# A change to a kernel

A Trainium2 kernel in raw Bass. Each change is traced through the code before it is run; then its result is given, and at the end why.

## The inputs

From the reference program:

~~~python
D_MODEL = 1024
BATCH = 1
SEQ = 1024
DEPTH = 2
DEC_BATCH = 8
DEC_SEQ = 4
PAST_LEN = 2048
PAGE_SIZE = 128
HEAD_DIM = 64
A_HEADS = 4
A_KV_HEADS = 2
IDX_HEADS = 4
IDX_DIM = 64
TOPK_MAX = 256
Q_BLOCK = 128
B_HEADS = 4
B_DK = 64
B_DV = 64
C_HEADS = 4
C_PATTERNS = ((128, 1), (512, 4), (2048, 16))
C_MAX_WINDOW = 2048
D_HEADS = 4
RET_DECAY_BASE = 5.0
ROPE_BASE = 10000.0
LIN_CHUNK = 64
N_BUCKETS = 32
MAX_DISTANCE = 2048
D_FF = -(-8 * D_MODEL // (3 * 256)) * 256
EPS = 1e-6
NEG_BIG = -1e30
F_FLOOR = 1e-30
D_IN = sum(w for _, w in IN_SPLITS)
MIX_WIDTH = (A_HEADS + C_HEADS + D_HEADS) * HEAD_DIM + B_HEADS * B_DV
kernel_name = 'hymba_style_dsa_hgrn2_dilated_retention_step'
F32 = jnp.float32
_drawn_inputs = setup_inputs
def setup_inputs(seed: int = 0) -> dict:
    key = jax.random.key(seed)
    ks = jax.random.split(key, 20)
    n_pages = PAST_LEN // PAGE_SIZE
    n_used = DEC_BATCH * n_pages
    n_pool = n_used + (n_used + 3) // 4
    c_buf = min(C_MAX_WINDOW, PAST_LEN)
    nrm = lambda k, shape, s: s * jax.random.normal(k, shape, F32)
    page_table = jax.random.permutation(ks[7], n_pool)[:n_used].reshape(DEC_BATCH, n_pages).astype(jnp.int32)
    return {
        'x_prompt': nrm(ks[0], (BATCH, SEQ, D_MODEL), 1.0),
        'x_sample': nrm(ks[1], (DEC_BATCH, DEC_SEQ, D_MODEL), 1.0),
        'cache_a_kv': nrm(ks[2], (DEPTH, n_pool, PAGE_SIZE, 2, A_KV_HEADS, HEAD_DIM), 1.0),
        'cache_a_kidx': nrm(ks[3], (DEPTH, n_pool, PAGE_SIZE, IDX_DIM), 1.0),
        'cache_c_kv': nrm(ks[4], (DEPTH, DEC_BATCH, c_buf, 2, C_HEADS, HEAD_DIM), 1.0),
        'state_hgrn': nrm(ks[5], (DEPTH, DEC_BATCH, B_HEADS, B_DK, B_DV), 1.0),
        'state_ret': nrm(ks[6], (DEPTH, DEC_BATCH, D_HEADS, HEAD_DIM, HEAD_DIM), 1.0),
        'page_table': page_table,
        'norm_mix': 1.0 + nrm(ks[8], (DEPTH, D_MODEL), 0.05),
        'w_in': nrm(ks[9], (DEPTH, D_MODEL, D_IN), D_MODEL ** -0.5),
        'hgrn_lb_logits': nrm(ks[10], (DEPTH, B_HEADS * B_DK), 1.0),
        'hgrn_norm': 1.0 + nrm(ks[11], (DEPTH, B_DV), 0.05),
        'rel_bias': nrm(ks[12], (N_BUCKETS, A_HEADS + C_HEADS), 0.1),
        'w_out': nrm(ks[13], (DEPTH, MIX_WIDTH, D_MODEL), MIX_WIDTH ** -0.5),
        'norm_ffn': 1.0 + nrm(ks[14], (DEPTH, D_MODEL), 0.05),
        'w_gate': nrm(ks[15], (DEPTH, D_MODEL, D_FF), D_MODEL ** -0.5),
        'w_up': nrm(ks[16], (DEPTH, D_MODEL, D_FF), D_MODEL ** -0.5),
        'w_down': nrm(ks[17], (DEPTH, D_FF, D_MODEL), D_FF ** -0.5),
        'norm_final': 1.0 + nrm(ks[18], (D_MODEL,), 0.05),
    }
def setup_inputs(seed=0):
    import zlib
    import numpy as np
    out = dict(_drawn_inputs(seed))
    spreads = {}
    factors = {'rel_bias': 4.374}
    for name, (base, spread) in spreads.items():
        noise = np.random.default_rng([zlib.crc32(name.encode()), seed]).standard_normal(out[name].shape)
        drawn = base * np.exp(spread * noise) if base else spread * noise
        out[name] = jnp.asarray(drawn.astype(out[name].dtype))
    for name, factor in factors.items():
        out[name] = (out[name] * factor).astype(out[name].dtype)
    return out
~~~

## The kernel

This version passes the check below. Parts that the changes do not touch are left out, as marked.

~~~python
from contextlib import ExitStack
import math
import numpy as np
import concourse.bass as bass
from concourse import mybir
F32 = mybir.dt.float32
F32R = mybir.dt.float32r
BF16 = mybir.dt.bfloat16
U32 = mybir.dt.uint32
I32 = mybir.dt.int32
ALU = mybir.AluOpType
ACT = mybir.ActivationFunctionType
AX = mybir.AxisListType.X
P = 128
D = 1024
DEPTH = 2
SEQ = 1024
NB, NT = 8, 4
NS = NB * NT
TT = SEQ + NS
KR = D // P
NCH, CW = 3, TT // 3
TILES = SEQ // P
PAST, PAGE, NPAGE, POOL = 2048, 128, 16, 160
E = 64
H = 4
FF = 2816
FR = FF // P
TOPK = 256
EPS = 1e-6
NEG = -1e30
F_FLOOR = 1e-30
SW = PAST + NS
CK = 896
CW_KEYS = CK + NS
SLOT = 8 * 132
NSLOT = 4
J_A, J_B, J_CV, J_C, J_D, J_OUT, J_GU = 0, 7, 15, 17, 21, 29, 37
PART = 6
NPART, LASTR = FR // PART, FR % PART
PJ = 2 * PART + KR
NJOBS = J_GU + NPART * PJ + 2 * LASTR + KR
PROJ_JOBS = 7 + 8 + 6 + 8
_c = [0]
def _take(n):
    _c[0] += n
    return _c[0] - n
C_ONES, C_BD, C_ROT = _take(P), _take(P), _take(P)
C_LM = _take(8 * P)
C_ID = C_LM
C_QD, C_KD = _take(2 * P), _take(2 * P)
C_QDS, C_KDS = _take(2 * NT), _take(2 * NT)
C_EBD = _take(2 * 16)
C_REP = _take(P)
C_TOK = _take(NS)
C_TRI = _take(P)
C_SEQM = _take(NS)
C_NM = _take(NB)
C_BITF = _take(32)
NCONST = _c[0]
DECAYS = H * (P + NS)
LINE = 2180
XO, MIX, AQ, AV, BI, CR, CV, SC, SS, QZA, WORK = (
    0, 8448, 16896, 20064, 21252, 23556, 27780, 30084, 35332, 34308, 37412)
SQ, VAR = 8448, 16896
BR, WKEY, IQ, RELU, IQZ, IOWN, FLAGS = 0, 6336, 8448, 11616, 13664, 14176, 11616
IKB = [CR, CR + 2048, CR + 4096, BR]
NIK = len(IKB)
HALF = PAST // 2
KB = [WKEY, MIX, 14848]
SP, SPT = 10560, 12672
LOGITS = [[10560, 11584, 12608], [0, 1024, 2048]]
BIAS = [WKEY, 3072]
PTS = [[13632, 14656], [5120, 6144]]
QF, KG, TB, ATT_B, ATT_D = AQ, AQ + 2 * TT, WKEY, 12672, AQ
ZB = AQ
TW = [0, 528, 264, 128, 64, 32, 16, 8]
KT = SC
ST, SIN, VB, KTS, ATS = KT + 2048, KT + 3072, KT + 4096, KT + 6144, KT + 6400
DILB, CP, CPT, QZC = 7168, 0, 1024, 2304
CB = [AQ, AQ + 2 * CK, BI]
ROPE, DEC, DR, DV = CR, CR + 2 * TT, AQ, CV
MIXD = MIX + 6 * TT
HNH, HDH = 8448, 16896
HDL = HDH + PART * TT
WH = HDL + PART * TT
SIL = WH + NSLOT * 1024
HT = SIL + 3 * CW
INIT = 16896
SCO = [0, 384, 896, 1536, 2304, 3200]
def build(nc, xT, wjobs, gains, consts, bits_u, ropet, decays, onehot, linemask, relb, lblog, ptab,
          ikT, kT_pool, v_pool, ckT, cv, sh, sr,
          yT, akT, aikT, avP, avS, ckTo, cvP, cvS, hgP, hgS, rtP, rtS):
    ctx = ExitStack()
    with ctx:
        def sb(name, shape, dt=F32, stack=ctx):
            return stack.enter_context(nc.sbuf_tensor(name, shape, dt))
        with ExitStack() as once:
            Hn = sb("Hn", [P, KR, TT], F32, once)
            WS = sb("WS", [P, NSLOT, SLOT], F32, once)
            U = sb("U", [P, WORK], F32, once)
        HnR = sb("HnR", [P, KR, TT], F32R)
        WSR = sb("WSR", [P, NSLOT, SLOT], F32R)
        sb("U_0", [P, HNH])
        HNHR = sb("HNHR", [P, KR, TT], F32R)
        HDHR = sb("HDHR", [P, PART * TT], F32R)
        HDLR = sb("HDLR", [P, PART * TT], F32R)
        WHR = sb("WHR", [P, NSLOT, 1024], F32R)
        sb("U_1", [P, WORK - SIL])
        X = U[:, XO:XO + KR * TT].rearrange("p (r t) -> p r t", t=TT)
        CT = sb("CT", [P, NCONST])
        BITU = sb("BITU", [P, 32], U32)
        GN = sb("GN", [P, 2 * KR * DEPTH + KR + DEPTH])
        LBL = sb("LBL", [P, 2, DEPTH])
        LBS = sb("LBS", [P, DEPTH, 2])
        sm = sb("sm", [P, 160])
        smu = sb("smu", [P, 32], U32)
        dgt = sb("dgt", [P, 2, P])
        PT = sb("PT", [1, NB * NPAGE], I32)
        PS = ctx.enter_context(nc.psum_tensor("PS", [P, 8, 512], F32))
        PSF = PS[:, :, :].rearrange("p b n -> p (b n)")
        bline = nc.dram_tensor("bline", (8, LINE), F32, kind="Internal").ap()
        btile = nc.dram_tensor("btile", (8, P, SEQ), F32, kind="Internal").ap()
        bsamp = nc.dram_tensor("bsamp", (8, NT, SW), F32, kind="Internal").ap()
        xres = nc.dram_tensor("xres", (P, KR, TT), F32, kind="Internal").ap()
        bdil = nc.dram_tensor("bdil", (H, NT, CW_KEYS), F32, kind="Internal").ap()
        init_in = ctx.enter_context(nc.semaphore("init_in"))
        line_ps = ctx.enter_context(nc.semaphore("line_ps"))
        line_sb = ctx.enter_context(nc.semaphore("line_sb"))
        line_out = ctx.enter_context(nc.semaphore("line_out"))
        line_tab = ctx.enter_context(nc.semaphore("line_tab"))
        lb_step = ctx.enter_context(nc.semaphore("lb_step"))
        layer_done = ctx.enter_context(nc.semaphore("layer_done"))
        layer_go = ctx.enter_context(nc.semaphore("layer_go"))
        scrap = ctx.enter_context(nc.semaphore("scrap"))
        w_in = [ctx.enter_context(nc.semaphore(f"w_in{i}")) for i in range(NSLOT)]
        layer_sems = []
        def sem(name):
            s = ctx.enter_context(nc.semaphore(name))
            layer_sems.append(s)
            return s
        nrm_sq, nrm_sum, nrm_var, nrm_std, nrm_done = map(sem, ("nrm_sq", "nrm_sum", "nrm_var", "nrm_std", "nrm_done"))
        pj_ps, pj_ev = sem("pj_ps"), sem("pj_ev")
        out_dma, x_out, x_in = sem("out_dma"), sem("x_out"), sem("x_in")
        sc_ps, sc_relu, sc_acc = sem("sc_ps"), sem("sc_relu"), sem("sc_acc")
        iqz0, iqz = sem("iqz0"), sem("iqz")
        ik_in = [sem(f"ik_in{i}") for i in range(NB)]
        ss_ps, ss_relu, ss_wsel, ss_sum, ss_done = map(sem, ("ss_ps", "ss_relu", "ss_wsel", "ss_sum", "ss_done"))
        bi_in = [sem("bi_in0"), sem("bi_in1")]
        at_qk, at_add, at_max, at_exp, at_dg, at_tr, at_pt, at_pv, at_o = map(
            sem, ("at_qk", "at_add", "at_max", "at_exp", "at_dg", "at_tr", "at_pt", "at_pv", "at_o"))
        qz0, qz = sem("qz0"), sem("qz")
        kp_in = [sem("kp_in0"), sem("kp_in1"), sem("kp_in2")]
        vp_in = [sem("vp_in0"), sem("vp_in1"), sem("vp_in2")]
        as_k, as_qk, as_max, as_exp, as_dg, as_tr, as_pt, as_v, as_mix = map(
            sem, ("as_k", "as_qk", "as_max", "as_exp", "as_dg", "as_tr", "as_pt", "as_v", "as_mix"))
        wo_ps, wo_add = sem("wo_ps"), sem("wo_add")
        tab_in, st_in = sem("tab_in"), sem("st_in")
        g_act, g_rot, g_rotd = sem("g_act"), sem("g_rot"), sem("g_rotd")
        g_zero, g_qf, g_z, g_att, g_msk, g_msa, g_sat = map(
            sem, ("g_zero", "g_qf", "g_z", "g_att", "g_msk", "g_msa", "g_sat"))
        g_ready, g_tr, g_kn, g_kv, g_s, g_in, g_vb = map(
            sem, ("g_ready", "g_tr", "g_kn", "g_kv", "g_s", "g_in", "g_vb"))
        g_sin, g_skv, g_sst, g_o, g_sq, g_mean, g_cen, g_var, g_std, g_mix = map(
            sem, ("g_sin", "g_skv", "g_sst", "g_o", "g_sq", "g_mean", "g_cen", "g_var", "g_std", "g_mix"))
        gu_ps, gu_silu, gu_h = sem("gu_ps"), sem("gu_silu"), sem("gu_h")
        w_split, dn_ps, dn_add = sem("w_split"), sem("dn_ps"), sem("dn_add")
        sbias_in = sem("sbias_in")
        def cst(c, n):
            return CT[:, c:c + n]
        ident = cst(C_ID, P)
        def rows(base, n):
            return U[:, base:base + n * TT].rearrange("p (r t) -> p r t", t=TT)
        aq, iq, br, cr, dr = rows(AQ, 3), rows(IQ, 3), rows(BR, 6), rows(CR, 4), rows(DR, 6)
        na = U[:, AV:AV + 9 * 132].rearrange("p (i c) -> p i c", c=132)
        ncv = U[:, CV:CV + 9 * 256].rearrange("p (i c) -> p i c", c=256)
        nbi = U[:, BI:BI + 9 * 256].rearrange("p (i c) -> p i c", c=256)
        ndv = U[:, DV:DV + 9 * 256].rearrange("p (i c) -> p i c", c=256)
        mixall = rows(MIX, KR)
        mixa, mixb, mixc, mixd = (mixall[:, 2 * m:2 * m + 2, :] for m in range(4))
        kld, qed = Hn[:, 4:6, :], Hn[:, 6:8, :]
        scs = [U[:, SC + SCO[i - 2]:SC + SCO[i - 2] + (i + 1) * P] for i in range(2, TILES)]
        ss = U[0:NS, SS:SS + SW]
        def bc(ap, axis, n):
            dims = [list(q) for q in ap.ap]
            dims.insert(axis, [0, n])
            return bass.AP(ap.tensor, ap.offset, dims)
        def DG(u):
            return dgt[:, u % 2, :]
        MX, RS, RC = sm[:, 0:2], sm[:, 2:4], sm[:, 4:6]
        WQ = sm[:, 8:44].rearrange("p (i h) -> p i h", h=4)
        WCOL = sm[:, 44:45]
        CNT, NEED, CGT = sm[:, 45:52], sm[:, 52:59], sm[:, 59:66]
        GMIX, GFFN, HG = sm[:, 66:74], sm[:, 74:82], sm[:, 82:83]
        LB, OML = sm[:, 83:85], sm[:, 85:87]
        SMX, SRS, SRC = sm[:, 87:88], sm[:, 88:89], sm[:, 89:90]
        WSEL = sm[:, 96:128]
        THR, CAND, KEEP, SGN = smu[:, 0:7], smu[:, 7:14], smu[:, 14:21], smu[:, 21:28]
        THRF, CANDF = THR.bitcast(F32), CAND.bitcast(F32)
        GFIN = GN[:, 2 * KR * DEPTH:2 * KR * DEPTH + KR]
        def slot(j, n):
            return WS[:, j % NSLOT, 0:n]
        SLOT_SUM = [16 * ((NJOBS - 1 - i) // NSLOT + 1) for i in range(NSLOT)]
        def loaded(eng, L, j, more=0):
            eng.wait_ge(w_in[j % NSLOT], L * SLOT_SUM[j % NSLOT] + 16 * (j // NSLOT + 1) + more * 16)
# ... lines 206 to 219 left out
        for r in range(6):
            proj.append((J_D + r, "T", dr[:, r, :], 128))
        for r in range(2):
            proj.append((J_D + 6 + r, "N", ndv[:, :, r * P:(r + 1) * P], 128))
        PI, PA, PB, PCV, PC, PD = (range(0, 4), range(4, 7), range(7, 15), range(15, 17), range(17, 21),
                                   range(21, 29))
        PROJ_NO = {q[0]: n for n, q in enumerate(proj)}
        def ffn_place(j):
            p = min((j - J_GU) // PJ, NPART)
            return p, j - J_GU - p * PJ, PART if p < NPART else LASTR
        def job_floats(j):
            if j == J_A + 3:
                return 8 * 132
            if j < J_GU:
                return 1024
            _, i, n = ffn_place(j)
            return 1024 if i < 2 * n else n * P
        def slot_used(j):
            if j in PROJ_NO:
                return pj_ps, PROJ_NO[j] + 1
            if j < J_GU:
                return wo_ps, 3 * (j - J_OUT + 1)
            p, i, n = ffn_place(j)
            if i < 2 * n:
                return gu_ps, 3 * PART * p + 3 * (i // 2 + 1)
            return dn_ps, 3 * KR * p + 3 * (i - 2 * n) + 3
        UNITS = [(h, i) for h in range(H) for i in range(TILES)]
        GRP = [(i + 4) // 4 for _, i in UNITS]
        GT = [sum(GRP[:u]) for u in range(len(UNITS) + 1)]
        NU, NG = len(UNITS), GT[-1]
        STEPS_B = [(0, r, half) for r in range(2) for half in range(2)] + [
            (l, r, 0) for l in range(1, 8) for r in range(2)]
        STEPS_D = STEPS_B[0:4]
        NB_DVE = 12
        def att_units(k):
            at = (ATT_B, ATT_D)[k]
            return U[:, at:at + 4096].rearrange("p (r a c t) -> p r a c t", r=2, a=2, c=TILES)
        ats = U[0:NS, ATS:ATS + P].rearrange("p (h t) -> p h t", h=H)
        klt = U[:, KT:KT + 2048].rearrange("p (r c e) -> p r c e", r=2, c=TILES)
        sts = U[:, ST:ST + 1024].rearrange("p (c r e) -> p c r e", c=TILES, r=2)
        qf, kg, f0 = rows(QF, 2), rows(KG, 2), br[:, 2:4, :]
        blk = [f0]
        for l in range(1, 8):
            o = TB + 2 * sum(TW[1:l])
            blk.append(U[:, o:o + 2 * TW[l]].rearrange("p (r n) -> p r n", r=2))
        def queries(cols, l):
            if l == 0:
                return cols
            return cols.rearrange("p (n s w) -> p n s w", s=2, w=1 << (l - 1))[:, :, 1, :]
        def blocks(cols, l):
            return cols if l == 0 else cols.rearrange("p (n w) -> p n w", w=1 << (l - 1))
        block = ctx.enter_context(nc.Block())
        def pages(eng, L, pool_ap, dst, done, n, part=0):
            _, places = nc.values_load_multi_w_load_instructions(
                PT[0:1, n * NPAGE:(n + 1) * NPAGE], engines=bass.OrderedEngineSet([eng.engine]),
                min_val=0, max_val=POOL - 1)
            for p in range(NPAGE):
                o = dst + p * PAGE
                eng.dma_start(U[part:part + pool_ap.shape[1], o:o + PAGE],
                              pool_ap[bass.ds(places[p] + L * POOL, 1)].rearrange("a p n -> (a p) n")
                              ).then_inc(done, 16)
        @block.gpsimd
        def _(pool):
            with pool.Fori(0, DEPTH) as L:
                def load(j, n):
                    if j >= NSLOT:
                        pool.wait_ge(*slot_used(j - NSLOT))
                    pool.dma_start(slot(j, n), wjobs[bass.ds(L * NJOBS + j, 1), :, 0:n].rearrange(
                        "a p n -> (a p) n")).then_inc(w_in[j % NSLOT], 16)
                for j in range(NJOBS):
                    if j == J_D + 4:
                        pool.wait_ge(at_o, NU)
                        pool.memset(U[:, ATT_B:ATT_B + 4096], 0.0).then_inc(g_zero, 1)
                    load(j, job_floats(j))
                for i in range(NSLOT):
                    pool.wait_ge(w_in[i], L * SLOT_SUM[i] + SLOT_SUM[i])
                pool.sem_inc(scrap, 1)
                pool.drain().then_inc(layer_done, 1)
                pool.wait_ge(layer_go, L + 1)
                pool.sem_inc(scrap, 1)
        @block.sync
        def _(sp):
            for t, a in ((X, xT), (CT[:, :], consts), (BITU[:, :], bits_u), (GN[:, :], gains),
                         (LBL[:, :, :], lblog), (PT[:, :], ptab), (U[0:32, INIT:INIT + LINE], onehot),
                         (U[0:8, INIT + LINE:INIT + 2 * LINE], linemask),
                         (U[0:32, INIT + 2 * LINE:INIT + 2 * LINE + 8], relb)):
                sp.dma_start(t, a).then_inc(init_in, 16)
            sp.wait_ge(line_sb, 5)
            sp.dma_start(bline, U[0:8, INIT + 3 * LINE:INIT + 4 * LINE]).then_inc(line_out, 16)
            sp.wait_ge(line_out, 16)
            line = bline.tensor
            sp.dma_start(btile, bass.AP(line, 1155, [[LINE, 8], [-1, P], [1, SEQ]])).then_inc(line_tab, 16)
            sp.dma_start(bsamp[:, :, 0:PAST], bass.AP(line, 3, [[LINE, 8], [-1, NT], [1, PAST]])
                         ).then_inc(line_tab, 16)
            for n in range(NB):
                sp.dma_start(bsamp[:, :, PAST + n * NT:PAST + (n + 1) * NT],
                             bass.AP(line, PAST + 3, [[LINE, 8], [-1, NT], [1, NT]])).then_inc(line_tab, 16)
            sp.wait_ge(line_tab, 16 * 10)
            for h in range(H):
                src = bsamp[4 + h]
                sp.dma_start(bdil[h, :, 0:384].rearrange("t (j r) -> t j r", r=4),
                             src[:, 0:1536].rearrange("t (j r) -> t j r", r=16)[:, :, 0:4]).then_inc(line_tab, 16)
                sp.dma_start(bdil[h, :, 384:CW_KEYS], src[:, 1536:SW]).then_inc(line_tab, 16)
            sp.wait_ge(line_tab, 16 * 18)
            with sp.Fori(0, DEPTH) as L:
                outs = [0]
                def lay(a):
                    s = a[bass.ds(L, 1)]
                    return s.rearrange({3: "a p n -> (a p) n", 4: "a p r n -> (a p) r n"}[len(s.shape)])
                def store(dst, src):
                    sp.dma_start(dst, src).then_inc(out_dma, 16)
                    outs[0] += 1
                def bias_tile(h, at, buf, uses):
                    if h >= 2:
                        sp.wait_ge(at_add, uses + 8 * (h - 1))
                    sp.dma_start(U[:, buf + (h % 2) * SEQ:buf + (h % 2 + 1) * SEQ],
                                 btile[at]).then_inc(bi_in[h % 2], 16)
                sp.dma_start(xres, X).then_inc(x_out, 16)
                sp.dma_start(U[32:48, SS:SS + SW], bsamp[0:4].rearrange("h t s -> (h t) s")).then_inc(sbias_in, 16)
                for n in (0, 1, 2, 4, 5, 6, 3, 7):
                    if n == 3:
                        sp.wait_ge(nrm_done, 3)
                        sp.wait_ge(x_out, 16)
                    pages(sp, L, ikT, IKB[n % NIK], ik_in[n], n, n // NIK * 64)
                sp.wait_ge(pj_ev, 4 * len(PI))
                store(lay(aikT), iq[0:64, 2, :])
                store(lay(avP), na[:, 0:8, 0:P])
                store(lay(avS), na[0:NS, 8, 0:P])
                for n in (0, 2, 1):
                    if n == 1:
                        sp.wait_ge(ss_ps, 1)
                    pages(sp, L, kT_pool, KB[n], kp_in[n], n)
                sp.wait_ge(pj_ev, 4 * (PA[-1] + 1))
                store(lay(akT), aq[:, 2, :])
                sp.wait_ge(pj_ev, 4 * (PC[-1] + 1))
                store(lay(ckTo), cr[:, 2:4, :])
                store(lay(cvP), ncv[:, 0:8, :])
                store(lay(cvS), ncv[0:NS, 8, :])
                for n in range(3, NB):
                    sp.wait_ge(as_k, n - 2)
                    pages(sp, L, kT_pool, KB[n % 3], kp_in[n % 3], n)
                for n in (0, 1, 2, 4, 6):
                    if n == 0:
                        sp.wait_ge(as_k, 7)
                    elif n == 1:
                        sp.wait_ge(as_k, 8)
                    elif n > 2:
                        sp.wait_ge(as_v, n - 2)
                    pages(sp, L, v_pool, KB[n % 3], vp_in[n % 3], n)
                sp.wait_ge(as_v, 7)
                for h in range(H):
                    bias_tile(h, h, BIAS[0], 0)
                sp.wait_ge(at_o, NU)
                sp.dma_start(U[:, SIN:SIN + 1024], lay(sh)).then_inc(st_in, 16)
                sp.wait_ge(g_sst, 1)
                store(lay(hgP), U[:, ST + 7 * P:ST + 8 * P])
                store(lay(hgS), U[:, SIN:SIN + 1024])
                sp.wait_ge(g_mix, 1)
                sp.dma_start(U[64:80, DILB:DILB + CW_KEYS], bdil.rearrange("h t s -> (h t) s")).then_inc(sbias_in, 16)
                for h in range(H):
                    bias_tile(h, 4 + h, BIAS[1], NU)
                for n in range(NB):
                    if n >= 3:
                        sp.wait_ge(as_k, NB + n - 2)
                    sp.dma_start(U[:, CB[n % 3]:CB[n % 3] + 2 * CK],
                                 ckT[bass.ds(L * NB + n, 1)].rearrange("a p n -> (a p) n")).then_inc(kp_in[n % 3], 16)
                for n in range(NB):
                    if n < 3:
                        sp.wait_ge(as_k, NB + (7, 8, 8)[n])
                    else:
                        sp.wait_ge(as_v, NB + n - 2)
                    sp.dma_start(U[:, CB[n % 3]:CB[n % 3] + 2 * CK],
                                 cv[bass.ds(L * NB + n, 1)].rearrange("a p n -> (a p) n")).then_inc(vp_in[n % 3], 16)
                sp.wait_ge(out_dma, 144)
                sp.wait_ge(as_mix, 2)
                sp.dma_start(X, xres).then_inc(x_in, 16)
                sp.dma_start(U[:, ROPE:ROPE + 2 * TT], ropet).then_inc(tab_in, 16)
                sp.dma_start(U[:, DEC:DEC + DECAYS], decays).then_inc(tab_in, 16)
                sp.dma_start(U[:, SIN:SIN + 1024], lay(sr)).then_inc(st_in, 16)
                sp.wait_ge(g_sst, 2)
                store(lay(rtP), U[:, ST + 7 * P:ST + 8 * P])
                store(lay(rtS), U[:, SIN:SIN + 1024])
                sp.wait_ge(out_dma, 176)
                sp.wait_ge(layer_done, 4 * (L + 1))
                sp.sem_inc(scrap, 1)
                sp.sem_clear(range(layer_sems[0].num, layer_sems[-1].num + 1))
                sp.sem_inc(layer_go, 1)
            sp.wait_ge(nrm_done, 3)
            sp.dma_start(yT, Hn[:, :, :]).then_inc(out_dma, 16)
            sp.wait_ge(out_dma, 16)
        @block.tensor
        def _(pe):
# ... lines 412 to 417 left out
            def norm(k):
                for c in range(NCH):
                    pe.wait_ge(nrm_sq, k * NCH + c + 1)
                    for r in range(KR):
                        i = mm(PS[:, c, 0:CW], cst(C_ONES, P), U[:, SQ + r * TT + c * CW:SQ + r * TT + (c + 1) * CW],
                               start=r == 0, stop=r == KR - 1)
                    i.then_inc(nrm_sum, 1)
# ... lines 425 to 459 left out
            def score_sample():
                pe.wait_ge(sc_relu, 24)
                pe.wait_ge(iqz, 1)
                for p in range(NIK):
                    pe.wait_ge(ik_in[p], 16 * NPAGE)
                    pe.wait_ge(ik_in[p + 4], 16 * NPAGE)
                    q = U[:, IQZ + p * P:IQZ + (p + 1) * P]
                    for b in range(4):
                        mm(PS[:, b, :], q, U[:, IKB[p] + b * 512:IKB[p] + (b + 1) * 512],
                           start=p == 0, stop=p == NIK - 1)
                    i = mm(PS[:, 4, 0:NS], q, U[:, IOWN:IOWN + NS], start=p == 0, stop=p == NIK - 1)
                i.then_inc(ss_ps, 1)
                pe.wait_ge(ss_relu, 1)
                pe.wait_ge(ss_wsel, 1)
                for b in range(5):
                    w = 512 if b < 4 else NS
                    m = mm(PS[0:NS, b, 0:w], WSEL, U[:, BR + b * 512:BR + b * 512 + w],
                           start=True, stop=True)
                m.then_inc(ss_sum, 1)
            def attend(k, q_at, k_at, v_at):
                lg, pt = LOGITS[k], PTS[k]
                for s in range(-1, NU + 2):
                    if s + 1 < NU:
                        u = s + 1
                        h, i = UNITS[u]
                        n = (i + 1) * P
                        if u >= 2:
                            pe.wait_ge(at_add, k * NU + u - 1)
                        for o in range(0, n, 512):
                            w = min(512, n - o)
                            m = mm(PS[:, 2 * (u % 2) + o // 512, 0:w], q_at(h, i * P, P), k_at(h, o, w),
                                   start=True, stop=True)
                        m.then_inc(at_qk, 1)
                    if 1 <= s <= NU:
                        u = s - 1
                        h, i = UNITS[u]
                        pe.wait_ge(at_dg, k * NU + u + 1)
                        for g in range(GRP[u]):
                            G = GT[u] + g
                            if k * NG + G >= 2:
                                pe.wait_ge(at_pt, k * NG + G - 1)
                            for j in range(4 * g, min(4 * g + 4, i + 1)):
                                m = mm(PS[:, 4 + G % 2, (j % 4) * P:(j % 4 + 1) * P],
                                       U[:, lg[u % 3] + j * P:lg[u % 3] + (j + 1) * P],
                                       DG(u), start=True, stop=True)
                            m.then_inc(at_tr, 1)
                    if s >= 2:
                        u = s - 2
                        h, i = UNITS[u]
                        a = (h % 2) * 64
                        pe.wait_ge(at_pt, k * NG + GT[u + 1])
                        if k * NU + u >= 2:
                            pe.wait_ge(at_o, k * NU + u - 1)
                        for j in range(i + 1):
                            m = mm(PS[a:a + 64, 6 + u % 2, 0:P], v_at(h, j),
                                   U[:, pt[u % 2] + j * P:pt[u % 2] + (j + 1) * P], start=j == 0, stop=j == i)
                        m.then_inc(at_pv, 1)
            def sample_a():
                pe.wait_ge(pj_ev, 4 * (PC[-1] + 1))
                pe.wait_ge(qz, 1)
                for n in range(NB):
                    pe.wait_ge(kp_in[n % 3], 16 * NPAGE * (n // 3 + 1))
                    q = U[:, QZA + n * P:QZA + (n + 1) * P]
                    for b in range(4):
                        o = KB[n % 3] + b * 512
                        mm(PS[:, b, :], q, U[:, o:o + 512], start=n == 0, stop=False)
                    mm(PS[:, 4, 0:NS], q, aq[:, 2, SEQ:TT], start=n == 0, stop=False).then_inc(as_k, 1)
                pe.wait_ge(sbias_in, 16)
                pe.wait_ge(ss_done, 2)
                for b in range(5):
                    w = 512 if b < 4 else NS
                    m = mm(PS[:, b, 0:w], CT[0:48, C_REP:C_REP + P], U[0:48, SS + b * 512:SS + b * 512 + w],
                           start=False, stop=True)
                m.then_inc(as_qk, 1)
                pe.wait_ge(as_dg, 1)
                pt = SPT
                for b in range(5):
                    if b == 4:
                        pe.wait_ge(as_pt, 1)
                    for j in range(4 * b, min(4 * b + 4, 17)):
                        w = P if j < 16 else NS
                        m = mm(PS[0:w, 4 + b % 4, (j % 4) * P:(j % 4 + 1) * P],
                               U[:, SP + j * P:SP + j * P + w], DG(0), start=True, stop=True)
                    m.then_inc(as_tr, 1)
                pe.wait_ge(as_pt, 5)
                mm(PS[:, 1, 0:P], na[0:NS, 8, 0:P], U[0:NS, pt + 16 * P:pt + 17 * P], start=True, stop=False,
                   skip_group_check=True)
                for n in range(NB):
                    pe.wait_ge(vp_in[n % 3], 16 * NPAGE * (n // 3 + 1))
                    out = PS[:, 1, 0:P].rearrange("p (h t) -> p h t", h=H)[:, :, n * NT:(n + 1) * NT]
                    for j in range(NPAGE):
                        pj = U[:, pt + j * P:pt + (j + 1) * P].rearrange("p (h t) -> p h t", h=H)
                        o = KB[n % 3] + j * P
                        m = mm(out, U[:, o:o + P], pj[:, :, n * NT:(n + 1) * NT], start=False,
                               stop=j == NPAGE - 1, skip_group_check=True)
                    m.then_inc(as_v, 1)
            def sample_c():
                pe.wait_ge(at_o, 2 * NU)
                pe.wait_ge(qz, 2)
                for n in range(NB):
                    pe.wait_ge(kp_in[n % 3], 16 * NPAGE * (3, 3, 2)[n % 3] + 16 * (n // 3 + 1))
                    for hp in range(2):
                        q = U[:, QZC + hp * 1152 + n * P:QZC + hp * 1152 + (n + 1) * P]
                        o = CB[n % 3] + hp * CK
                        f = n == 0 and hp == 0
                        mm(PS[:, 0, :], q, U[:, o:o + 512], start=f, stop=False)
                        mm(PS[:, 1, 0:384], q, U[:, o + 512:o + CK], start=f, stop=False, skip_group_check=True)
                        m = mm(PS[:, 1, 384:384 + NS], q, cr[:, 2 + hp, SEQ:TT], start=False, stop=False,
                               skip_group_check=True)
                    m.then_inc(as_k, 1)
                rep = CT[64:80, C_REP:C_REP + P]
                mm(PS[:, 1, 384:384 + NS], CT[0:NS, C_REP:C_REP + P], CT[0:NS, C_SEQM:C_SEQM + NS],
                   start=False, stop=False, skip_group_check=True).then_inc(as_qk, 1)
                pe.wait_ge(as_qk, 2)
                pe.wait_ge(sbias_in, 32)
                mm(PS[:, 0, :], rep, U[64:80, DILB:DILB + 512], start=False, stop=True)
                mm(PS[:, 1, 0:384], rep, U[64:80, DILB + 512:DILB + CK], start=False, stop=True, skip_group_check=True)
                mm(PS[:, 1, 384:384 + NS], rep, U[64:80, DILB + CK:DILB + CW_KEYS], start=False, stop=True,
                   skip_group_check=True).then_inc(as_qk, 1)
                pe.wait_ge(as_dg, 2)
                pt = CPT
                for b in range(2):
                    for j in range(4 * b, 4 * b + 4):
                        w = P if j < 7 else NS
                        m = mm(PS[0:w, 4 + b, (j % 4) * P:(j % 4 + 1) * P],
                               U[:, CP + j * P:CP + j * P + w], DG(0), start=True, stop=True)
                    m.then_inc(as_tr, 1)
                pe.wait_ge(as_pt, 7)
                for hp in range(2):
                    mm(PS[:, 6 + hp, 0:64], ncv[0:NS, 8, hp * P:(hp + 1) * P],
                       U[0:NS, pt + 7 * P + hp * 64:pt + 7 * P + hp * 64 + 64], start=True, stop=False,
                       skip_group_check=True)
                for n in range(NB):
                    pe.wait_ge(vp_in[n % 3], 16 * NPAGE * (3, 3, 2)[n % 3] + 16 * (n // 3 + 1))
                    for hp in range(2):
                        out = PS[:, 6 + hp, 0:64].rearrange("p (h t) -> p h t", h=2)[:, :, n * NT:(n + 1) * NT]
                        for j in range(7):
                            pj = U[:, pt + j * P + hp * 64:pt + j * P + hp * 64 + 64].rearrange(
                                "p (h t) -> p h t", h=2)
                            o = CB[n % 3] + j * 256 + hp * P
                            m = mm(out, U[:, o:o + P], pj[:, :, n * NT:(n + 1) * NT], start=False,
                                   stop=j == 6, skip_group_check=True)
                    m.then_inc(as_v, 1)
            def project_out(L):
                pe.wait_ge(g_mix, 2)
                for m in range(KR):
                    loaded(pe, L, J_OUT + m)
                    w = slot(J_OUT + m, 1024).rearrange("p (k c) -> p k c", c=P)
                    for c in range(NCH):
                        u = 3 * m + c
                        if u >= 6:
                            pe.wait_ge(wo_add, u - 5)
# ... lines 612 to 620 left out
                def o_at(h, c):
                    a, r = (h % 2) * 64, h // 2
                    return PS[a:a + 64, 2 * r + c // 4, (c % 4) * P:(c % 4 + 1) * P]
                def keys(l, a, r):
                    return Hn[a:a + 64, 2 + r, :] if k == 1 else kg[a:a + 64, r, :]
                def quer(l, a, r):
                    return Hn[a:a + 64, r, :] if k == 1 else (br if l == 0 else qf)[a:a + 64, r, :]
                def transposes(r):
                    for c in range(TILES):
                        m = pe.transpose(PS[:, 6 + c // 4, (c % 4) * P:(c % 4 + 1) * P], kl[:, r, c * P:(c + 1) * P],
                                         ident)
                    m.then_inc(g_tr, 1)
                def values(r):
                    for c in range(TILES):
                        for a in range(2):
                            h = a + 2 * r
                            m = mm(o_at(h, c), nbd[:, c, h * 64:(h + 1) * 64], att[:, r, a, c, :],
                                   start=c % 4 == 0, stop=False, skip_group_check=True)
                def products(r):
                    for c in range(TILES):
                        for a in range(2):
                            h = a + 2 * r
                            m = mm(PS[a * 64:a * 64 + 64, 5 - r, c * 64:(c + 1) * 64],
                                   klt[:, r, c, a * 64:a * 64 + 64], nbd[:, c, h * 64:(h + 1) * 64],
                                   start=True, stop=True, skip_group_check=True)
                    m.then_inc(g_kv, 1)
# ... lines 647 to 720 left out
            def head_mean(k, src, ready, done, times):
                pe.wait_ge(*ready)
                pe.wait_ge(g_sst, k + 1)
                for r in range(2):
                    for c in range(NCH):
                        m = mm(PS[:, 3 * r + c, 0:CW], cst(C_BD, P), src[:, r, c * CW:(c + 1) * CW],
                               start=True, stop=True)
                m.then_inc(done, 1)
            def rotate():
                pe.wait_ge(pj_ev, 4 * PROJ_JOBS)
                for u in range(12):
                    r, c = divmod(u, NCH)
                    if u >= 4:
                        pe.wait_ge(g_rotd, u - 3)
                    mm(PS[:, u % 4, 0:CW], cst(C_ROT, P), dr[:, r, c * CW:(c + 1) * CW],
                       start=True, stop=True).then_inc(g_rot, 1)
            def split_products(out, w, x, n):
                for k in range(n):
                    wh, wl = w(k)
                    xh, xl = x(k)
                    mm(out, wh, xh, start=k == 0, stop=False)
                    mm(out, wh, xl, start=False, stop=False)
                    i = mm(out, wl, xh, start=False, stop=k == n - 1)
                return i
            def halves(j):
                hi = WHR[:, j % NSLOT, :]
                lo = WSR[:, j % NSLOT, 0:1024]
                return lambda k: (hi[:, k * P:(k + 1) * P], lo[:, k * P:(k + 1) * P])
            def ffn_part(f, n):
                for r in range(n):
                    jg, ju = J_GU + 2 * r, J_GU + 2 * r + 1
                    pe.wait_ge(w_split, f * PJ + 2 * r + 2)
                    for c in range(NCH):
                        t = 3 * r + c
                        if r == 0:
                            pe.wait_ge(nrm_done, NCH + c + 1)
                            pe.wait_ge(dn_add, f * (3 * KR) + (3 * KR - 3 if c == 0 else 3 * KR))
                        pe.wait_ge(gu_h, f * (3 * PART) + t + 1)
                        def x(k):
                            return HNHR[:, k, c * CW:(c + 1) * CW], HnR[:, k, c * CW:(c + 1) * CW]
                        for b, j in enumerate((jg, ju)):
                            i = split_products(PS[:, 2 * (t % 3) + b, 0:CW], halves(j), x, KR)
                        i.then_inc(gu_ps, 1)
                pe.wait_ge(gu_h, f * (3 * PART) + 3 * n + 3)
                for m in range(KR):
                    j = J_GU + 2 * n + m
                    pe.wait_ge(w_split, f * PJ + 2 * n + m + 1)
                    if m >= 2:
                        pe.wait_ge(dn_add, f * (3 * KR) + 3 * KR + 3 * (m - 1))
                    for c in range(NCH):
                        def x(k):
                            o = k * TT + c * CW
                            return HDHR[:, o:o + CW], HDLR[:, o:o + CW]
                        split_products(PS[:, 3 * (m % 2) + c, 0:CW], halves(j), x, n).then_inc(dn_ps, 1)
            with pe.Fori(0, DEPTH) as L:
                norm(0)
                pe.wait_ge(nrm_done, 3)
                project(L, PI)
                score_prompt()
                score_sample()
                pe.wait_ge(ss_done, 1)
                for group in (PA, PB, PCV, PC):
                    project(L, group)
                def qa(h, o, w):
                    a = (h // 2) * 64
                    return aq[a:a + 64, h % 2, o:o + w]
                def ka(h, o, w):
                    a = (h // 2) * 64
                    return aq[a:a + 64, 2, o:o + w]
                sample_a()
                pe.wait_ge(as_mix, 1)
                attend(0, qa, ka, lambda h, j: na[:, j, (h // 2) * 64:(h // 2) * 64 + 64])
                pe.wait_ge(at_o, NU)
                gla(0, STEPS_B)
                head_mean(0, rows(ZB, 2), (g_sq, 1), g_mean, 1)
                pe.wait_ge(g_var, 1)
                def qc(h, o, w):
                    a = (h % 2) * 64
                    return cr[a:a + 64, h // 2, o:o + w]
                def kc(h, o, w):
                    a = (h % 2) * 64
                    return cr[a:a + 64, 2 + h // 2, o:o + w]
                pe.wait_ge(g_mix, 1)
                attend(1, qc, kc, lambda h, j: ncv[:, j, h * 64:(h + 1) * 64])
                sample_c()
                pe.wait_ge(as_mix, 2)
                project(L, PD)
                rotate()
                pe.wait_ge(g_rotd, 12)
                gla(1, STEPS_D)
                head_mean(1, mixd, (g_o, 2), g_mean, 2)
                head_mean(1, Hn[:, 0:2, :], (g_sq, 2), g_mean, 3)
                project_out(L)
                norm(1)
                with pe.Fori(0, NPART) as f:
                    ffn_part(f, PART)
                ffn_part(NPART, LASTR)
                pe.drain().then_inc(layer_done, 1)
                pe.wait_ge(layer_go, L + 1)
                pe.sem_inc(scrap, 1)
            norm(0)
        @block.scalar
        def _(act):
            def copy(out, in_):
                return act.activation(out, in_, ACT.Copy)
            act.wait_ge(init_in, 9 * 16)
            act.wait_ge(line_out, 16)
            act.wait_ge(lb_step, 1)
            act.activation(sm[:, 132:136], sm[:, 132:136], ACT.Exp).then_inc(lb_step, 1)
            def norm(k):
                for c in range(NCH):
                    act.activation(U[:, SQ:SQ + KR * TT].rearrange("p (r t) -> p r t", t=TT)[:, :, c * CW:(c + 1) * CW],
                                   X[:, :, c * CW:(c + 1) * CW], ACT.Square).then_inc(nrm_sq, 1)
                for c in range(NCH):
                    act.wait_ge(nrm_var, k * NCH + c + 1)
                    v = U[:, VAR + c * CW:VAR + (c + 1) * CW]
                    act.activation(v, v, ACT.Sqrt).then_inc(nrm_std, 1)
            def project(nos):
                for n in nos:
                    j, kind, dst, nc_ = proj[n]
                    act.wait_ge(pj_ps, n + 1)
# ... lines 842 to 866 left out
            def diag_rows(base, h):
                return U[:, base + h * 32:base + h * 32 + 1056].rearrange("p (n c) -> p n c", c=132)[:, :, 0:NT]
            def sample_cols(row):
                return row[:, SEQ:TT].rearrange("p (n t) -> p n t", t=NT)
            def spread_iq():
                act.wait_ge(iqz0, 1)
                for h in range(H):
                    a = (h % 2) * 64
                    for g in range(2):
                        copy(diag_rows(IQZ + g * 4 * NT, h)[g * 64:g * 64 + 64, 0:4],
                             sample_cols(iq[:, h // 2, :])[a:a + 64, g * 4:g * 4 + 4])
                for g in range(2):
                    i = copy(U[g * 64:g * 64 + 64, IOWN:IOWN + NS], iq[0:64, 2, SEQ:TT])
                i.then_inc(iqz, 1)
# ... lines 881 to 891 left out
            def attend(k):
                lg, pt = LOGITS[k], PTS[k]
                for s in range(NU + 2):
                    if s < NU:
                        h, i = UNITS[s]
                        n = (i + 1) * P
                        act.wait_ge(at_max, k * NU + s + 1)
                        l = U[:, lg[s % 3]:lg[s % 3] + n]
                        act.activation(l, l, ACT.Exp, bias=MX[:, s % 2:s % 2 + 1],
                                       accum_out=RS[:, s % 2:s % 2 + 1]).then_inc(at_exp, 1)
                    if 1 <= s <= NU:
                        u = s - 1
                        h, i = UNITS[u]
                        if u >= 2:
                            act.wait_ge(at_pv, k * NU + u - 1)
                        for g in range(GRP[u]):
                            G = GT[u] + g
                            act.wait_ge(at_tr, k * NG + G + 1)
                            w = P * (min(4 * g + 4, i + 1) - 4 * g)
                            copy(U[:, pt[u % 2] + g * 512:pt[u % 2] + g * 512 + w], PS[:, 4 + G % 2, 0:w]
                                 ).then_inc(at_pt, 1)
                    if s >= 2:
                        u = s - 2
                        h, i = UNITS[u]
                        a = (h % 2) * 64
                        act.wait_ge(at_pv, k * NU + u + 1)
                        copy((mixa, mixc)[k][a:a + 64, h // 2, i * P:(i + 1) * P], PS[a:a + 64, 6 + u % 2, 0:P]
                             ).then_inc(at_o, 1)
            def sample(L, k):
# ... lines 921 to 936 left out
                if k == 0:
                    for n in (3, 5, 7):
                        act.wait_ge(as_v, n - 2)
                        pages(act, L, v_pool, KB[n % 3], vp_in[n % 3], n)
                act.wait_ge(as_v, NB * (k + 1))
                for h in range(H):
# ... lines 943 to 988 left out
            def gates(f, n):
                for t in range(3 * n):
                    act.wait_ge(gu_ps, f * (3 * PART) + t + 1)
                    act.activation(U[:, SIL + (t % 3) * CW:SIL + (t % 3 + 1) * CW], PS[:, 2 * (t % 3), 0:CW],
                                   ACT.Silu).then_inc(gu_silu, 1)
# ... lines 994 to 1060 left out
            def halve(hi, lo, x):
                v.tensor_copy(hi, x)
                v.drain()
                return tt(out=lo, in0=x, in1=hi.bitcast(F32), op=ALU.subtract)
# ... lines 1065 to 1165 left out
            def attend(k):
                lg, bi = LOGITS[k], BIAS[k]
                def diagonal(u):
                    v.wait_ge(at_exp, k * NU + u + 1)
                    v.reciprocal(RC[:, u % 2:u % 2 + 1], RS[:, u % 2:u % 2 + 1])
                    v.drain()
                    ts(DG(u), ident, RC[:, u % 2:u % 2 + 1], None, ALU.mult).then_inc(at_dg, 1)
                for s in range(NU + 1):
                    if s < NU:
                        h, i = UNITS[s]
                        n = (i + 1) * P
                        if i == 0:
                            v.wait_ge(bi_in[h % 2], 16 * (2 * k + h // 2 + 1))
                        v.wait_ge(at_qk, k * NU + s + 1)
                        if s >= 3:
                            v.wait_ge(at_tr, k * NG + GT[s - 2])
                        l = U[:, lg[s % 3]:lg[s % 3] + n]
                        o = 1024 * (s % 2)
                        stt(out=l, in0=PSF[:, o:o + n], scalar=E ** -0.5,
                            in1=U[:, bi + (h % 2) * SEQ + SEQ - n:bi + (h % 2) * SEQ + SEQ],
                            op0=ALU.mult, op1=ALU.add).then_inc(at_add, 1)
                        v.drain()
                        if k == 0 and i >= 2:
                            tt(out=l, in0=l, in1=scs[i - 2], op=ALU.add)
                            v.drain()
                        v.tensor_reduce(MX[:, s % 2:s % 2 + 1], l, AX, ALU.max)
                        v.drain()
                        ts(MX[:, s % 2:s % 2 + 1], MX[:, s % 2:s % 2 + 1], -1.0, None, ALU.mult).then_inc(at_max, 1)
                    if s >= 1:
                        diagonal(s - 1)
# ... lines 1196 to 1210 left out
            def add_out():
                v.wait_ge(x_in, 16)
                for m in range(KR):
                    for c in range(NCH):
                        u = 3 * m + c
                        v.wait_ge(wo_ps, u + 1)
                        xx = X[:, m, c * CW:(c + 1) * CW]
                        tt(out=xx, in0=PS[:, u % 6, 0:CW], in1=xx, op=ALU.add).then_inc(wo_add, 1)
# ... lines 1219 to 1253 left out
            def decay_b():
                v.wait_ge(g_act, 2)
                for r in range(2):
                    ts(f0[:, r, :], f0[:, r, :], OML[:, r:r + 1], LB[:, r:r + 1], ALU.mult, ALU.add)
                v.drain()
                ts(f0, f0, F_FLOOR, None, ALU.max)
# ... lines 1260 to 1262 left out
                def mask(l, rows_, groups):
                    m = CT[0:rows_, C_LM + l * P:C_LM + l * P + rows_].bitcast(I32)
                    return bc(queries(m, l), 1, groups)
                def diagonal(s, r, half):
                    v.wait_ge(g_att, s + 1)
                    v.copy_predicated(att[:, r, :, 4 * half:4 * half + 4, :],
                                      bc(bc(cst(C_ID, P).bitcast(I32), 1, 4), 1, 2),
                                      PSF[:, 1024 * (s % 3):1024 * (s % 3 + 1)].rearrange(
                                          "p (a c t) -> p a c t", a=2, c=4)).then_inc(g_msk, 1)
                def level(s, l, r):
                    cols = att[:, r].rearrange("p a c t -> p (a c) t")
                    w = 1 << (l - 1)
                    v.copy_predicated(cols.rearrange("p g (n s w) -> p g n s w", s=2, w=w)[:, :, :, 1, :],
                                      mask(l, P, 16),
                                      PSF[:, 1024 * (s % 3):1024 * (s % 3 + 1)].rearrange(
                                          "p (g n w) -> p g n w", g=16, w=w)).then_inc(g_msk, 1)
                def update(l, r):
                    w, n = 1 << (l - 1), TT if l < 3 else SEQ
                    qs, ks = (x[:, r, 0:n].rearrange("p (n s w) -> p n s w", s=2, w=w) for x in (qf, kg))
                    b = blk[l - 1][:, r, 0:n // w]
                    tt(out=qs[:, :, 1, :], in0=qs[:, :, 1, :], in1=bc(b[:, 0::2], 2, w), op=ALU.mult)
                    tt(out=ks[:, :, 0, :], in0=ks[:, :, 0, :], in1=bc(b[:, 1::2], 2, w), op=ALU.mult
                       ).then_inc(g_z, 1)
# ... lines 1286 to 1391 left out
            def split_weights(L, f, i, n):
                j = J_GU + i
                loaded(v, L, j, f * (PJ // NSLOT))
                halve(WHR[:, j % NSLOT, 0:n], WSR[:, j % NSLOT, 0:n], slot(j, n)
                      ).then_inc(w_split, 1)
# ... lines 1397 to 1458 left out
def _bucket(dist):
    max_exact = 16
    d = np.maximum(dist, 0)
    df = np.maximum(d, 1).astype(np.float32)
    large = max_exact + (np.log(df / np.float32(max_exact)) / np.float32(math.log(2048 / max_exact))
                         * np.float32(16)).astype(np.int32)
    return np.where(d < max_exact, d, np.minimum(large, 31))
# ... lines 1466 to 1523 left out
def _columns():
# ... lines 1525 to 1531 left out
    jobs = {
# ... lines 1533 to 1536 left out
        J_CV: [r("cv", a, 128) for a in (0, 128)],
        J_D: [r(n, a, 128) for n in ("dq", "dk", "dg", "dv") for a in (0, 128)],
    }
    return jobs
def _layout(inp):
    f = np.float32
    W = np.zeros((DEPTH, NJOBS, P, SLOT), f)
# ... lines 1544 to 1575 left out
    return {
        "xT": xT, "wjobs": W.reshape(DEPTH * NJOBS, P, SLOT), "gains": gains, "consts": ct, "bits_u": bits,
        "ropet": rope, "decays": decays, "onehot": onehot, "linemask": line, "relb": inp["rel_bias"], "lblog": lbl,
        "ptab": inp["page_table"].reshape(1, -1), "ikT": ikT, "kT_pool": kv[:, :, 0].transpose(0, 2, 1),
        "v_pool": kv[:, :, 1], "ckT": ckT, "cv": cv, "sh": st(inp["state_hgrn"]), "sr": st(inp["state_ret"]),
    }
_OUTS = [("yT", (P, KR, TT)), ("akT", (DEPTH, P, TT)), ("aikT", (DEPTH, E, TT)), ("avP", (DEPTH, P, 8, P)),
         ("avS", (DEPTH, NS, P)), ("ckTo", (DEPTH, P, 2, TT)), ("cvP", (DEPTH, P, 8, 256)), ("cvS", (DEPTH, NS, 256)),
         ("hgP", (DEPTH, P, P)), ("hgS", (DEPTH, P, 1024)), ("rtP", (DEPTH, P, P)), ("rtS", (DEPTH, P, 1024))]
def kernel(**inputs):
# ... lines 1586 to 1590 left out
    args = [nc.dram_tensor(k, a.shape, mybir.dt.from_np(a.dtype), kind="ExternalInput").ap()
            for k, a in arrays.items()]
    args += [nc.dram_tensor(k, s, F32, kind="ExternalOutput").ap() for k, s in _OUTS]
# ... lines 1594 to 1613 left out
~~~

## The check

Each version is built for the chip and then run in the instruction-level simulator with its race detector on. The run must end, and the outputs must be finite and agree with the reference within bounds. A version can fail by a data race, a semaphore race, a deadlock, NaN or inf, wrong values, a read of memory that it has not written, or a refusal by the build. The simulator fills memory that was never written with NaN and refuses most reads of bytes that still belong to an earlier tile.

## Change 1, to the kernel above

~~~diff
--- before.py
+++ after.py
@@ -133,6 +133,7 @@
         layer_done = ctx.enter_context(nc.semaphore("layer_done"))
         layer_go = ctx.enter_context(nc.semaphore("layer_go"))
         scrap = ctx.enter_context(nc.semaphore("scrap"))
+        kq_in = [ctx.enter_context(nc.semaphore(f"kq_in{i}")) for i in range(3)]
         w_in = [ctx.enter_context(nc.semaphore(f"w_in{i}")) for i in range(NSLOT)]
         layer_sems = []
         def sem(name):
@@ -290,6 +291,10 @@
                     if j == J_D + 4:
                         pool.wait_ge(at_o, NU)
                         pool.memset(U[:, ATT_B:ATT_B + 4096], 0.0).then_inc(g_zero, 1)
+                    if j == J_D + 2:
+                        for n in (3, 5, 7):
+                            pool.wait_ge(as_k, n - 2)
+                            pages(pool, L, kT_pool, KB[n % 3], kq_in[n // 2 - 1], n)
                     load(j, job_floats(j))
                 for i in range(NSLOT):
                     pool.wait_ge(w_in[i], L * SLOT_SUM[i] + SLOT_SUM[i])
@@ -355,7 +360,7 @@
                 store(lay(ckTo), cr[:, 2:4, :])
                 store(lay(cvP), ncv[:, 0:8, :])
                 store(lay(cvS), ncv[0:NS, 8, :])
-                for n in range(3, NB):
+                for n in (4, 6):
                     sp.wait_ge(as_k, n - 2)
                     pages(sp, L, kT_pool, KB[n % 3], kp_in[n % 3], n)
                 for n in (0, 1, 2, 4, 6):
@@ -514,11 +519,14 @@
                             m = mm(PS[a:a + 64, 6 + u % 2, 0:P], v_at(h, j),
                                    U[:, pt[u % 2] + j * P:pt[u % 2] + (j + 1) * P], start=j == 0, stop=j == i)
                         m.then_inc(at_pv, 1)
-            def sample_a():
+            def sample_a(L):
                 pe.wait_ge(pj_ev, 4 * (PC[-1] + 1))
                 pe.wait_ge(qz, 1)
                 for n in range(NB):
-                    pe.wait_ge(kp_in[n % 3], 16 * NPAGE * (n // 3 + 1))
+                    if n in (3, 5, 7):
+                        pe.wait_ge(kq_in[n // 2 - 1], L * (16 * NPAGE) + 16 * NPAGE)
+                    else:
+                        pe.wait_ge(kp_in[n % 3], 16 * NPAGE * (1 + (n > 3)))
                     q = U[:, QZA + n * P:QZA + (n + 1) * P]
                     for b in range(4):
                         o = KB[n % 3] + b * 512
@@ -557,7 +565,7 @@
                 pe.wait_ge(at_o, 2 * NU)
                 pe.wait_ge(qz, 2)
                 for n in range(NB):
-                    pe.wait_ge(kp_in[n % 3], 16 * NPAGE * (3, 3, 2)[n % 3] + 16 * (n // 3 + 1))
+                    pe.wait_ge(kp_in[n % 3], 16 * NPAGE * (2, 2, 1)[n % 3] + 16 * (n // 3 + 1))
                     for hp in range(2):
                         q = U[:, QZC + hp * 1152 + n * P:QZC + hp * 1152 + (n + 1) * P]
                         o = CB[n % 3] + hp * CK
@@ -787,7 +795,7 @@
                 def ka(h, o, w):
                     a = (h // 2) * 64
                     return aq[a:a + 64, 2, o:o + w]
-                sample_a()
+                sample_a(L)
                 pe.wait_ge(as_mix, 1)
                 attend(0, qa, ka, lambda h, j: na[:, j, (h // 2) * 64:(h // 2) * 64 + 64])
                 pe.wait_ge(at_o, NU)
~~~

### Trace

1. The hunks, in order.
 - Adds three semaphores `kq_in0..2`, created before `w_in` and outside `layer_sems`.
 - GpSimd program: at `j == J_D + 2` (job 23) it waits on `as_k` and issues `pages` for n = 3, 5, 7 into `KB[0]`, `KB[2]`, `KB[1]`, incrementing `kq_in[0]`, `[1]`, `[2]`.
 - Sync program: the key-page loop shrinks from 3..7 to (4, 6).
 - `sample_a(L)`: odd n ≥ 3 wait on `kq_in` with a per-layer base; the others wait on `kp_in` with `1 + (n > 3)`.
 - `sample_c`: the base counts of `kp_in` go from (3,3,2) to (2,2,1).
 - The call passes `L`.

2. Index map. `n // 2 - 1` gives 3→0, 5→1, 7→2, the same expression in the producer and in the wait. `n % 3` gives 3→0, 5→2, 7→1, so `KB[0]`=6336..8384, `KB[2]`=14848..16896, `KB[1]`=8448..10496. `sample_a` reads `KB[n % 3] + b * 512`, the same places. Matched.

3. Counts on `kp_in` in `sample_a`. Each `pages` call adds 16·16 = 256.
 - `kp_in[0]`: n=0, 6, so 512 in all. Waits: n=0 for 256, n=6 for 512.
 - `kp_in[1]`: n=1, 4, so 512. Waits: 256, 512.
 - `kp_in[2]`: n=2 only, so 256. Wait: 256.
 Each wait equals the sum of everything issued so far, and the second batch is issued only after `as_k` ≥ 2 or 4, which follows the first wait. No partial count can meet a wait.

4. Counts in `sample_c`. The bases are 512, 512, 256, then +16 per sequence. n=0: 528 on `kp_in[0]`; n=3: 544; n=6: 560. n=2: 272; n=5: 288. These agree with step 3. The `vp_in` waits keep 3, 3, 2: sync issues 0,1,2,4,6 and ScalarE issues 3,5,7, giving {0,3,6}, {1,4,7}, {2,5}. Untouched and right.

5. Does the layer-end clear hit `kq_in`, or should it have done? The clear covers `layer_sems[0].num` to `layer_sems[-1].num`; `kq_in` is created beforehand, next to `w_in`, which already lives on cumulative counts. Layer 0 waits for 256 and layer 1 for 512. Layer-1 increments come only after GpSimd passes `layer_go`, and PE consumed the layer-0 ones before its own `layer_done`. The arithmetic and the lifetime agree.

6. Could GpSimd see a stale `as_k` in layer 1, left at 16 from layer 0? Its loop ends with `layer_done`, then `pool.wait_ge(layer_go, L + 1)`; sync increments `layer_go` after its `sem_clear`. So `as_k` is zero when layer 1 reaches job 23.

7. Deadlock check on the GpSimd queue. Before the new block it has issued jobs 0..22. Job 22 waited for `slot_used(18)`, a job of the `J_C` group (17..20), which `project(L, PC)` consumes before `sample_a`. All of PC's weights (≤ 20) are loaded by then.
 PE enters `sample_a`, does n=0 once `qz` and `kp_in[0]` arrive, and `as_k` becomes 1, so GpSimd issues n=3. PE does n=1, 2 (`as_k` 3): sync issues n=4 at 2, GpSimd n=5 at 3. PE n=3: `as_k` 4, sync issues n=6. PE n=4: `as_k` 5, GpSimd issues n=7. PE finishes 5, 6, 7 and `as_k` is 8. No link of this chain depends on a later one.

8. What is held up behind the block? Jobs 23 and 24 load after `as_k` ≥ 5, and they serve `project(L, PD)`, after `sample_c`. Job 25 already waits for `at_o` ≥ NU, later than `as_k` 8. The `g_zero` memset stays behind that same wait. Nothing PE needs before `sample_a` sits in the queue behind the block.

9. Write-after-read on the slots, one by one.
 - n=3 over n=0 in `KB[0]`: `as_k` ≥ 1.
 - n=5 over n=2 in `KB[2]`: `as_k` ≥ 3.
 - n=7 over n=4 in `KB[1]`: `as_k` ≥ 5.
 - n=6 (sync) over n=3 (GpSimd): `as_k` ≥ 4.
 The increment sits on the last matmul of each n; the Trainium skill's TensorE page says matmuls complete in program order, so all earlier reads are over. PE waited for each full fill before it read, so write-after-write across the two issuing queues is ordered through PE as well.

10. Did the old sync position order n=3 against something else? On sync it followed the stores of `aikT`, `akT`, `cr`, `ncv`. Do those sources overlap the slots? `iq[..,2,:]` is 10560..11616, past `KB[1]`'s end at 10496. `aq` starts at 16896, exactly where `KB[2]` ends. `na` starts at 20064, `cr` at 23556, `ncv` at 27780. The attention scratch `SP` (10560) and `SPT` (12672..14848) lie between the slots. Disjoint, and `as_k` ≥ 1 also implies `pj_ev` for all of PC.

11. Value pages reuse the same slots. Sync's v n=0 waits `as_k` 7 (`KB[0]` last read by n=6), n=1 waits 8 (`KB[1]`, n=7), and n=2 follows the wait for 8 (`KB[2]`, n=5 gives 6). GpSimd's fills of n=5 and n=7 were waited for by PE before those counts. ScalarE's v 3, 5, 7 need `as_v` ≥ 1, later still.

12. New read: GpSimd now loads page indices from `PT`, and its program has no `init_in` wait. Is that read ordered with the initial DMA? ScalarE executes `act.wait_ge(init_in, 9 * 16)`, all nine loads, before `spread_iq` increments `iqz`; `score_sample` on PE waits for `iqz`; PE then reaches `as_k`; GpSimd waits for `as_k` ahead of `pages`. The chain reaches the read in layer 0, and nothing rewrites `PT`.

13. Legality. GpSimd issues plain F32 DMAs from DRAM into SBUF with a runtime offset, the form its `wjobs` loads have. There is no cast and no PSUM. The pattern is 128 partitions of 128 contiguous floats, about 128 runs per DMA and 48 DMAs per layer; the skill warns of descriptor overflow on the Pool queue for complex patterns, but at 16 bytes a descriptor one 16-page batch has about 2048 runs, 32 KiB a side, against 256 KiB for a 16-partition ring of 16 KiB each. `pages` names its engine by `eng.engine`, as for sync and ScalarE. Register allocation is not visible; three calls equal ScalarE's number.
 Semaphores come to about 110 against the 256 on the core, of which some are reserved. SBUF does not grow.

14. End of layer: GpSimd's `wait_ge` calls before `layer_done` name `w_in`, not `kq_in`. PE waited for all three in `sample_a` before its own `layer_done`, so no page DMA is in flight at the clear.

15. Weighing. Counts, slot reuse, clearing and queue order all close. The riskiest new access is GpSimd's read of `PT` without its own `init_in` wait, closed by `pool.wait_ge(as_k, n - 2)` through `iqz` and ScalarE's `init_in` wait. The left-out parts of `sample` and `spread_q` are not changed by the diff. The forecast is a pass, with a small remainder for the builder's handling of register loads on that engine.

Verdict before the run: it passes the check (chance of passing: 90 in 100).

### Result

The version passed the check. It also gave the right result on a Trainium2 chip.

## Why change 1 passed

A near version failed with a semaphore race:

~~~text
SemaphoreRace: Pool (I-649) increments semaphore 109:kq_in from 256 to 272 and is not ordered after PE (I-7571)'s wait for it >= 256, which can be met by Pool (I-391) (incremented it to 16), Pool (I-398) (incremented it to 32), Pool (I-405) (incremented it to 48), Pool (I-412) (incremented it to 64), Pool (I-419) (incremented it to 80), Pool (I-426) (incremented it to 96), Pool (I-433) (incremented it to 112), Pool (I-440) (incremented it to 128), Pool (I-447) (incremented it to 144), Pool (I-454) (incremented it to 160), Pool (I-461) (incremented it to 176), Pool (I-468) (incremented it to 192), Pool (I-475) (incremented it to 208), Pool (I-482) (incremented it to 224), Pool (I-489) (increm [cut]
~~~

From that version to this one:

~~~diff
--- before.py
+++ after.py
@@ -134,5 +134,5 @@
         layer_go = ctx.enter_context(nc.semaphore("layer_go"))
         scrap = ctx.enter_context(nc.semaphore("scrap"))
-        kq_in = ctx.enter_context(nc.semaphore("kq_in"))
+        kq_in = [ctx.enter_context(nc.semaphore(f"kq_in{i}")) for i in range(3)]
         w_in = [ctx.enter_context(nc.semaphore(f"w_in{i}")) for i in range(NSLOT)]
         layer_sems = []
@@ -295,5 +295,5 @@
                         for n in (3, 5, 7):
                             pool.wait_ge(as_k, n - 2)
-                            pages(pool, L, kT_pool, KB[n % 3], kq_in, n)
+                            pages(pool, L, kT_pool, KB[n % 3], kq_in[n // 2 - 1], n)
                     load(j, job_floats(j))
                 for i in range(NSLOT):
@@ -525,5 +525,5 @@
                 for n in range(NB):
                     if n in (3, 5, 7):
-                        pe.wait_ge(kq_in, L * (48 * NPAGE) + 8 * NPAGE * (n - 1))
+                        pe.wait_ge(kq_in[n // 2 - 1], L * (16 * NPAGE) + 16 * NPAGE)
                     else:
                         pe.wait_ge(kp_in[n % 3], 16 * NPAGE * (1 + (n > 3)))
~~~

The delicate place is completion counting for key pages 3, 5 and 7. GpSimd issues page set n=5 after `pool.wait_ge(as_k, n - 2)`, that is `as_k` ≥ 3. PE raises `as_k` to 3 with the last matmul of n=2, before it executes its `kq_in` wait for n=3. The n=5 increments may therefore start before that wait is met.

In the near version all three sets shared one `kq_in`. The wait for n=3 in layer 0 was `8 * NPAGE * (n - 1)` = 256, and the message reports a Pool increment from 256 to 272 that is not ordered after PE's wait for 256. That step is likely the first n=5 DMA. Early n=5 completions could fill in for missing n=3 ones.

The rule comes from the message, and the Trainium skill's DMA page gives the same one: DMAs in flight that share a semaphore can meet a wait before the earlier data has landed.

Here `kq_in[n // 2 - 1]` gives each set its own semaphore. Each gets 16 × 16 = 256 per layer, and PE waits for exactly 256, then 512. Layer 1's increments follow `pool.wait_ge(layer_go, L + 1)`, after PE's `layer_done`.

The reused `kp_in` is safe otherwise: n=4 needs `as_k` ≥ 2 and n=6 needs `as_k` ≥ 4, each after PE's earlier wait on that semaphore.

The trace in hindsight. The forecast was right. Steps 2 and 5 decided it: the index map gives one semaphore per set, and step 5 orders layer 1's increments after PE's layer-0 waits. Step 3 tested the same rule on `kp_in`.

The recount gives 110 semaphores, `sample_c` bases 512, 512, 256, and 2048 runs per set.

Step 15 ranked the `PT` read as the riskiest place. The trace never said that `as_k` ≥ 3 precedes the wait for n=3, which is why n=3 and n=5 cannot share a semaphore.

Step 13 left register allocation open and judged the Pool queue's descriptor load by an estimate alone. The build, the simulator run and the chip run settle both for this kernel.

To carry over. When page loads move to another queue with a semaphore of their own, check for each pair of batches on one semaphore that the later batch is issued only after the consumer's wait for the earlier one, or after the increments that this wait counts. If the gate is only the count of a matmul that comes before that wait, give the two batches separate semaphores.
